# A change to a kernel

A Trainium2 kernel in raw Bass. Each change is traced through the code before it is run; then its result is given, and at the end why.

## The inputs

From the reference program:

~~~python
D_MODEL = 1024
BATCH = 1
SEQ = 256
DEPTH = 2
DEC_BATCH = 8
DEC_SEQ = 16
PAST_LEN = 256
CHUNK = 64
N_A = DEPTH // 2
N_B = DEPTH - N_A
GMLP_BLOCK = 128
D_GATE = 2 * D_MODEL
N_SG = 8
SG_W = D_GATE // N_SG
N_HEADS = 8
NOPE_DIM = 64
ROPE_DIM = 32
V_DIM = 64
Q_RANK = 384
KV_RANK = 256
ROPE_THETA = 10000.0
Q_BLOCK = 128
SCALE = (NOPE_DIM + ROPE_DIM) ** -0.5
N_EGROUPS = 4
EXPERTS_PER_GROUP = 4
N_EXPERTS = N_EGROUPS * EXPERTS_PER_GROUP
TOP_K = 2
D_EXPERT = 512
EPS = 1e-6
NEG = -1e30
kernel_name = 'yoco_gmlp_mla_hmoe_stream_step'
~~~

The reference program's inputs, by name, type and shape:

~~~text
x_prompt: float32 [1, 256, 1024]
x_sample: float32 [8, 16, 1024]
cache_ckv: float32 [8, 256, 256]
cache_krope: float32 [8, 256, 32]
norm_mix: float32 [2, 1024]
norm_ffn: float32 [2, 1024]
gm_w_in: float32 [1, 1024, 4096]
gm_b_in: float32 [1, 4096]
gm_ln_g: float32 [1, 2048]
gm_ln_b: float32 [1, 2048]
gm_w_s: float32 [1, 8, 128, 128]
gm_b_s: float32 [1, 8, 128]
gm_w_out: float32 [1, 2048, 1024]
gm_b_out: float32 [1, 1024]
kv_norm: float32 [1024]
w_dkv: float32 [1024, 288]
kv_a_norm: float32 [256]
k_rope_norm: float32 [32]
w_uk: float32 [256, 8, 64]
w_uv: float32 [256, 8, 64]
k_nope_norm: float32 [64]
w_dq: float32 [1, 1024, 384]
q_a_norm: float32 [1, 384]
w_uq: float32 [1, 384, 8, 96]
q_nope_norm: float32 [1, 64]
q_rope_norm: float32 [1, 32]
w_o: float32 [1, 512, 1024]
moe_w_group: float32 [2, 1024, 4]
moe_b_group: float32 [2, 4]
moe_w_expert: float32 [2, 1024, 16]
moe_b_expert: float32 [2, 16]
moe_w1: float32 [2, 16, 1024, 512]
moe_w3: float32 [2, 16, 1024, 512]
moe_w2: float32 [2, 16, 512, 1024]
~~~

## The kernel

This version passes the check below. Parts that the changes do not touch are left out, as marked.

~~~python
from contextlib import ExitStack
import numpy as np
import concourse.bass as bass
from concourse import mybir
ALU = mybir.AluOpType
ACT = mybir.ActivationFunctionType
AX = mybir.AxisListType
F32 = mybir.dt.float32
F32R = mybir.dt.float32r
I32 = mybir.dt.int32
U32 = mybir.dt.uint32
P = 128
TILES = 3
SAMPLE = 2
TOK = TILES * P
# ... lines 16 to 21 left out
SEQ, DECB, DECS, PAST = 256, 8, 16, 256
# ... lines 23 to 40 left out
SENT = NE - KEPT
# ... lines 42 to 79 left out
def build(nc, A, O):
    top = ExitStack()
    with top:
# ... lines 83 to 100 left out
        ps = top.enter_context(nc.psum_tensor("ps", [P, 8, 512], F32))
# ... lines 102 to 183 left out
        v_mean, v_square, v_ready, h_mixed = map(sem, ["v_mean", "v_square", "v_ready", "h_mixed"])
# ... lines 185 to 261 left out
        def gm_vector(v):
# ... lines 263 to 312 left out
            for t in range(TILES):
# ... lines 314 to 317 left out
                nc.vector.tensor_tensor(h[:, t].rearrange("p (c n) -> p c n", c=2), h[:, t].rearrange("p (c n) -> p c n", c=2),
                                        ps[:, 2 * t:2 * t + 2], ALU.add).then_inc(h_mixed, 1)
                weigh_rows(v, 0, t)
# ... lines 321 to 598 left out
        both = sb("rt_both", [P, 2, TILES, NE], F32, moe)
# ... lines 600 to 607 left out
        hot = sb("rt_hot", [P, 2, TILES, CAP], F32, moe)
        ov = sb("rt_over", [P, 4, NE], F32, moe)
        ovb = sb("rt_over_block", [P, EXTRA, NE], F32, moe)
        ovb2 = sb("rt_over_block2", [P, EXTRA, NE], F32, moe)
        ovt = sb("rt_over_table", [P, 2 * EXTRA + 1], F32, moe)
        ovt_i = sb("rt_over_table_i", [P, 2 * EXTRA + 1], I32, moe)
        kept_hot = sb("rt_kept_hot", [CAP, KEPT, TOK], F32R, moe)
        near = tmp[:, :, 0:KEPT]
        kept = sb("rt_kept", [P, 2, TILES, KEPT], F32, moe)
        kept_w = sb("rt_kept_weight", [P, TILES, KEPT], F32, moe)
        kept_gate = sb("rt_kept_gate", [CAP, KEPT], F32, moe)
        sent_w = sb("rt_sent_weight", [P, 2, TILES], F32, moe)
        back_i = sb("rt_back_i", [P, 2 * TILES], U32, moe)
        moe.close()
        xT_rows = [rows[:, 3], spare[:, 0], rows[:, 3]]
        y_rows = [[rows[:, i] for i in range(4)] + [spare[:, i] for i in range(2)],
                  [raw[:, 0, i * D:(i + 1) * D] for i in range(4)] + [rows[:, i] for i in range(2)]]
        kept_y = low3[0:CAPS[1], 0:2 * D].rearrange("q (e x n) -> q e x n", e=1, x=2)
        SPREAD = [(0, 1), (2, 3), (4, 7)]
        BX, BA, BB, BH, BY, BR = 0, 2, 3, 4, 5, 7
        ROW_BANK = [[0, 2, 4], [2, 4, 0]]
        pad_written = sem("pad_written")
        rt_xn, rt_xT, rt_xTc, rt_logits = sem("rt_xn"), sem("rt_xT"), sem("rt_xTc"), sem("rt_logits")
        rt_exp, rt_picked, rt_rank = sem("rt_expd"), sem("rt_pickd"), sem("rt_rankd")
        rt_hot = sem("rt_hotd")
        rt_dst, rt_table, scattered = sem("rt_dstd"), sem("rt_table"), sem("scattered")
        x_loaded = [sem("x_loaded0"), sem("x_loaded1")]
        xT_done, xh_ready, xl_ready = sem("xT_done"), sem("xh_ready"), sem("xl_ready")
        silu_done, hid_done = sem("silu_done"), sem("hid_done")
        halves = sem("halves_copied")
        hT_done, hh_ready, hl_ready = sem("hT_done"), sem("hh_ready"), sem("hl_ready")
        y_out, y_stored, y_final = sem("y_out"), sem("y_stored"), sem("y_final")
        y_back, combined = [sem(f"y_back{t}") for t in range(TILES)], sem("combined")
        kept_T, kept_low, spread = sem("kept_T"), sem("kept_low"), sem("spread")
        over = [{k: sem(f"over{l}_{k}") for k in ("w", "x", "pe", "act", "hid", "st")} for l in range(2)]
        def at_least(eng, s, n):
            if not isinstance(n, int) or n > 0:
                eng.wait_ge(s, n)
        SLOT = [[2, 3, 4, 5, 0, 1], [0, 3, 4, 5, 1, 2]]
        RAW_BASE = [N_IN // 2 + N_OUT // 2] * 2 + [1] + [0] * 3
        def raw_count(l, slot, q):
            return RAW_BASE[slot] + NE // 2 * l + q + 1
        def w_in_expert(l, name, e):
            w = A[name][l, bass.ds(e, 1)]
            return w.rearrange("o (k p) n -> p (o k) n" if name == "moe_w2" else "o (p k) n -> p (o k) n", p=P)
        def moe_w_view(w, nk):
            return w.rearrange("p (k n) -> p k n", k=nk)
        def moe_sync(sp, l):
            m0, E0, S = M_MOE[l], NE * l, SLOT[l]
            def load(name, e, j, slot):
                if not (isinstance(j, int) and j < 6):
                    sp.wait_ge(w_used, m0 + j - 5)
                sp.dma_start(moe_w_view(w_raw[slot], KE if name == "moe_w2" else KD),
                             w_in_expert(l, name, e)).then_inc(raw_loaded[slot], 16)
            if l == 0:
                sp.wait_ge(utl_ready, PAIRS)
                load("moe_w1", 0, 0, S[0])
                load("moe_w3", 0, 1, S[1])
                sp.wait_ge(stored, V_STORED)
                load("moe_w1", 1, 2, S[2])
                load("moe_w3", 1, 3, S[3])
                sp.wait_ge(w_used, m0 - 1)
                load("moe_w2", 0, 4, S[4])
                sp.wait_ge(w_used, m0)
                load("moe_w1", 2, 5, S[5])
            else:
                sp.wait_ge(at_qTc, TILES)
                load("moe_w1", 0, 0, S[0])
                sp.wait_ge(sm_o, 1)
                load("moe_w3", 0, 1, S[1])
# ... lines 678 to 684 stand in the diff
                    load("moe_w1", e, 3 * e - 1, S[2 if par else 5])
                load("moe_w3", e, 3 * e, S[3 if par else 0])
                load("moe_w2", e - 1, 3 * e + 1, S[4 if par else 1])
            for e in range(2, 5):
                of_expert(e, e % 2)
            with sp.Fori(0, (NE - 6) // 2) as i:
                of_expert(2 * i + 5, 1)
                of_expert(2 * i + 6, 0)
            of_expert(NE - 1, 1)
            load("moe_w2", NE - 1, 3 * NE - 1, S[5])
            if l == 0:
                load_keys_up(sp)
            s, cap = over[l], CAPS[l]
            sp.wait_ge(rt_table, l + 1)
            n_over = sp.value_load(ovt_i[0:1, 2 * EXTRA:2 * EXTRA + 1], min_val=0, max_val=EXTRA)
            sp.sem_inc(s["st"], 16)
            with sp.If(n_over > 0):
                with sp.Fori(0, EXTRA) as i:
                    e = sp.value_load(ovt_i[0:1, bass.ds(i, 1)], min_val=0, max_val=NE - 1)
                    row = sp.value_load(ovt_i[0:1, bass.ds(i + EXTRA, 1)], min_val=0, max_val=SLOTS)
                    sp.wait_ge(y_stored, 16 * (E0 + SENT if l else NE))
                    sp.wait_ge(w_used, m0 + 3 * NE)
                    if l:
                        sp.wait_ge(spread, TILES)
                    at_least(sp, s["st"], 16 * i + 16)
                    sp.dma_start(rows[0:cap, 0, :], xrows[bass.ds(row, cap), :]).then_inc(s["x"], 16)
                    for slot, name in enumerate(("moe_w1", "moe_w3", "moe_w2")):
                        sp.dma_start(moe_w_view(raw[:, slot, :], KE if slot == 2 else KD),
                                     w_in_expert(l, name, e)).then_inc(s["w"], 16)
                    at_least(sp, s["act"], 5 * i + 5)
                    sp.dma_start(yrows[bass.ds(row, cap), :], rows[0:cap, 2, :]).then_inc(s["st"], 16)
                sp.wait_ge(s["st"], 16 * EXTRA + 16)
            if l == 0:
                load_row_weights(sp)
            sp.wait_ge(y_stored, 16 * (E0 + SENT if l else NE))
            sp.sem_inc(y_final, 1)
        def experts(eng, step, after=None):
            for e in range(5):
                step(e, e % 2, e // 2)
                if after and e in after:
                    after[e]()
            with eng.Fori(0, (NE - 6) // 2) as i:
                step(2 * i + 5, 1, i + 2)
                step(2 * i + 6, 0, i + 3)
            step(NE - 1, 1, NE // 2 - 1)
        def is_first(e):
            return isinstance(e, int) and e == 0
        def is_second(e):
            return isinstance(e, int) and e == 1
        def is_last(e):
            return isinstance(e, int) and e == NE - 1
        def moe_pool(g, l):
            cap = CAPS[l]
            if l == 0:
                g.dma_start(xrows[SLOTS:ROWS], A["x_prompt"][0, 0:CAP, :]).then_inc(pad_written, 16)
                g.wait_ge(gm_xn, 2 * TILES)
            g.dma_start(gain[:], A["norm_ffn"][l:l + 1, :].partition_broadcast(P)).then_inc(ld_gain, 16)
            g.wait_ge(rt_dst, l + 1)
            for t in range(TILES):
                for k in range(2):
                    g.indirect_dma_start(xrows[0:SLOTS], bass.IndirectOffsetOnAxis(ap=dst_i[:, TILES * k + t:TILES * k + t + 1], axis=0),
                                         rows[:, t], None).then_inc(scattered, 16)
            g.wait_ge(scattered, 16 * 2 * TILES * (l + 1))
            g.wait_ge(pad_written, 16)
            def load_x(e, par):
                row = g.value_load(first_i[0:1, bass.ds(e, 1)], min_val=0, max_val=SLOTS)
                g.wait_ge(xT_done, NE * l + (2 if isinstance(e, int) and e == 2 else e - 1))
                g.dma_start(rows[0:cap, par, :], xrows[bass.ds(row, cap), :]).then_inc(x_loaded[par], 16)
            for e in range(2, 4):
                load_x(e, e % 2)
# ... lines 755 to 786 left out
        def weigh_rows(v, l, t):
            if t == 0:
                v.wait_ge(ld_gain, 32 + 16 * l)
            v.wait_ge(h_mixed, TILES * l + t + 1)
            nc.vector.tensor_tensor(rows[:, t].rearrange("q (k p) -> q k p", k=KD), by_slice(h[:, t], KD), by_slice(gain[:], KD),
                                    ALU.mult).then_inc(rt_xn, 1)
# ... lines 793 to 883 left out
        def route_scalar(a, l):
            def square(t):
                a.wait_ge(h_mixed, TILES * l + t + 1)
# ... lines 887 to 953 left out
        def x_banks(cap, bank=BX):
            return ps[:, bank:bank + 2, 0:4 * CAP].rearrange("p b (k t) -> p b k t", t=CAP)[:, :, :, 0:cap]
        def h_bank(cap, bank=BH):
# ... lines 957 to 1074 left out
        def moe_vector(v, l):
# ... lines 1076 to 1129 left out
            def keep_rows():
                v.wait_ge(xT_done, E0 + 2)
                own, shape = spot[:, :, SENT:NE], [P, TILES, cap]
                for i in range(KEPT):
                    dve_link(v, nc.vector.tensor_tensor(hot[:, i, :, 0:cap], const[:, C_SLOT:C_SLOT + cap].unsqueeze(1).to_broadcast(shape),
                                                        own[:, :, i].unsqueeze(2).to_broadcast(shape), ALU.is_equal))
                dve_link(v, nc.vector.tensor_scalar(near, own, float(cap), None, ALU.is_le))
# ... lines 1137 to 1338 left out
        UNITS = [(0, 0, HEADS), (1, 0, HEADS // 2), (1, HEADS // 2, HEADS)]
        cTs = sb("at_cache_cT", [P, DECB, 2, KC], F32, at)
        krT = sb("at_krT", [QK, DECB + 1, KC], F32, at)
        psT = sb("at_psT", [P, 2, 4 * P], F32, at)
        new_rinv = sb("at_new_rinv", [P, P], F32, at)
        cTn = sb("at_cTn", [P, 2, P], F32, at)
        cqT = sb("at_cqT", [P, 3, P], F32, at)
        cst = sb("at_cache", [P, 2 * DECB, KVR + ROPE], F32, at)
        w_uk = sb("at_w_uk", [P, 2, HEADS * NOPE], F32, at)
        rinv = sb("at_rinv", [P, DECB, KC], F32, at)
        qa = sb("at_qa", [P, 2, DECB, HEADS * DECS], F32, at)
        sqT = qa[:].rearrange("p s b n -> p s (b n)")
        pcT = sb("at_pcT", [P, 2, HEADS, DECB, DECS], F32, at)
        wukT = pcT[0:QK].rearrange("p s h b q -> p (s h b q)").rearrange("p (h n) -> p h n", h=HEADS)
        gain2 = sb("at_gain", [P, D], F32, at)
        work = sb("at_work", [P, 4, D], F32, at)
        oT = sb("at_oT", [P, 4, TOK], F32, at)
        c_sb = sb("at_c", [P, TILES, KVR + ROPE], F32, at)
        q_sb = sb("at_q", [P, TILES, HEADS, QK], F32, at)
        kr = sb("at_krope", [P, TILES, ROPE], F32, at)
        rot = raw[:, 0, WCOL - 2 * 24 * 16:].rearrange("p (i n c) -> p i n c", i=2, c=ROPE // 2)
        g_kva, g_kr = sb("at_g_kva", [P, KVR], F32, at), sb("at_g_kr", [P, ROPE], F32, at)
        g_qr = sb("at_g_qr", [P, ROPE], F32, at)
        key_ms = gain2[:, 0:DECB * 2 * HEADS].rearrange("p (b n) -> p b n", b=DECB)
        g_qk = sb("at_g_qk", [QK, 3], F32, at)
        ast = sb("at_stat", [P, 64], F32, at)
        qT = sb("at_qT", [QK, 2, HEADS, P], F32, at)
        qTs = gain2[0:QK].rearrange("p (b n) -> p b n", b=DECB)
        turns = sb("at_turns", [P, 4, TILES, ROPE // 2], F32, at)
        kst = sb("at_kstat", [P, 3, HEADS], F32, at)
        kcat = sb("at_kcat", [P, 2, HEADS, QK], F32, at)
        cq_sb = kcat[:].rearrange("p a h n -> p (a h n)")[:, 0:TILES * QR].rearrange("p (t n) -> p t n", t=TILES)
        kTp = raw[0:QK, 1, 0:HEADS * SEQ].rearrange("p (h k) -> p h k", h=HEADS)
        vp = raw[:, 1, HEADS * SEQ:HEADS * SEQ + 2 * HEADS * VD].rearrange("p (t n) -> p t n", t=2)
        q_words = q_sb[:].rearrange("p t h n -> p (t h n)")
        s_sb = q_words[:, 0:DECB * KALL].rearrange("p (b k) -> p b k", b=DECB)
        sst = sb("at_sample_stat", [P, DECB, 3], F32, at)
        rmax = sb("at_rmax", [P, HEADS], F32, at)
        rsum = sb("at_rsum", [P, HEADS], F32, at)
        at.close()
        p_sb, pT = work[:, 0], work[:, 1]
        c_own = work[:, 2:4].rearrange("k a n -> k (a n)").rearrange("k (b r) -> k b r", b=DECB)
        w_dkv = raw[:, 0, 0:KD * (KVR + ROPE)].rearrange("p (k n) -> p k n", k=KD)
        w_dq = raw[:, 2, 0:KD * QR].rearrange("p (k n) -> p k n", k=KD)
        w_uv = raw[:, 1, KD * QR:].rearrange("p (k n) -> p k n", k=2)
        w_uq01 = raw[:, 1, 0:2 * HEADS * QK].rearrange("p (k n) -> p k n", k=2)
        w_uq2 = raw[:, 2, KD * QR:KD * QR + HEADS * QK]
        free0 = KD * (KVR + ROPE)
        cT = raw[:, 0, free0:free0 + 512].rearrange("p (a s t) -> p a s t", a=2, s=2)
        sq = raw[:, 0, free0 + 512:free0 + 1024]
        spread_ms = [psT[:].rearrange("p a n -> p (a n)"), sqT[:, 0]]
        w_o = raw[:, 2, :].rearrange("p (k n) -> p k n", k=4)
        ld_uq, ld_uv = sem("ld_uq"), sem("ld_uv")
        ld_atg, ld_wo = sem("ld_atg"), sem("ld_wo")
        ld_cache = [sem("ld_cache0"), sem("ld_cache1")]
        ch_T, ch_c, ch_K, ch_sq, ch_red, ch_norm = map(sem, ["ch_T", "ch_cd", "ch_K", "ch_sqd", "ch_redd", "ch_normd"])
        ch_spread, ch_turned, ch_rinv = map(sem, ["ch_spreadd", "ch_turned", "ch_rinvd"])
        w_scaled, row_inv, nw_copy = map(sem, ["w_scaledd", "row_invd", "nw_copy"])
        ld_uk = sem("ld_uk")
        qa_done, qa_copied = sem("qa_done"), sem("qa_copied")
        sm_s, sm_max, sm_exp, sm_p, sm_pT, sm_pTc, sm_pc, sm_pcc = map(
            sem, ["sm_s", "sm_maxd", "sm_expd", "sm_p", "sm_pT", "sm_pTc", "sm_pc", "sm_pcc"])
        sm_new, ld_own, own_zeroed = sem("sm_new"), sem("ld_own"), sem("own_zeroed")
        sm_o, pads_zeroed = sem("sm_o"), sem("pads_zeroed")
        at_xT, at_xc, at_proj, at_projc = map(sem, ["at_xTd", "at_xc", "at_proj", "at_projc"])
        at_lat, at_cqT, at_cqTc, at_qd, at_qc = map(
            sem, ["at_lat", "at_cqTd", "at_cqTc", "at_qd", "at_qc"])
        at_qn, at_qT, at_qTc = sem("at_qn"), sem("at_qTd"), sem("at_qTc")
        at_T, at_cTc, at_kv, at_sq, at_red, at_rt = map(sem, ["at_T", "at_cTc", "at_kv", "at_sqd", "at_red", "at_rt"])
        at_v, at_kcat, at_KT, at_kT = sem("at_v"), sem("at_kcatd"), sem("at_KT"), sem("at_kTd")
# ... lines 1409 to 1414 stand in the diff
            n = slice(8 * half, 8 * half + 8)
            sp.dma_start(cst[:, n, 0:KVR], A["cache_ckv"].rearrange("b (t p) r -> p (b t) r", p=P)[:, n]
                         ).then_inc(ld_cache[half], 16)
            sp.dma_start(cst[:, n, KVR:], A["cache_krope"].rearrange("b (t p) r -> p (b t) r", p=P)[:, n]
                         ).then_inc(ld_cache[half], 16)
        def load_keys_up(sp):
            sp.wait_ge(w_used, M_MOE[0] + 3 * NE - 3)
            sp.dma_start(w_uk[:], A["w_uk"].rearrange("(k p) h n -> p k (h n)", p=P)).then_inc(ld_uk, 16)
            load_cached(sp, 0)
            load_cached(sp, 1)
        def load_row_weights(sp):
            sp.wait_ge(w_used, M_MOE[0] + 3 * NE - 5)
            sp.dma_start(w_dq, A["w_dq"][0].rearrange("(p k) n -> p k n", p=P)).then_inc(ld_rows, 16)
            sp.wait_ge(w_used, M_MOE[0] + 3 * NE - 1)
            sp.dma_start(w_dkv, A["w_dkv"].rearrange("(p k) n -> p k n", p=P)).then_inc(ld_rows, 16)
            sp.wait_ge(w_used, M_MOE[0] + 3 * NE)
            up = A["w_uq"][0].rearrange("(p k) h n -> p k (h n)", p=P)
            sp.dma_start(w_uq01, up[:, 0:2]).then_inc(ld_uq, 16)
            sp.dma_start(w_uq2, up[:, 2]).then_inc(ld_uq, 16)
        def at_sync(sp):
            sp.dma_start(w_uv, A["w_uv"].rearrange("(k p) h n -> p k (h n)", p=P)).then_inc(ld_uv, 16)
            sp.wait_ge(at_qd, TILES)
            sp.dma_start(w_o, A["w_o"][0].rearrange("(k p) n -> p k n", p=P)).then_inc(ld_wo, 16)
        def at_pool(g):
            g.wait_ge(combined, TILES)
            g.dma_start(g_kva[:], A["kv_a_norm"].rearrange("(a n) -> a n", a=1).partition_broadcast(P)).then_inc(ld_atg, 16)
            g.dma_start(g_kr[:], A["k_rope_norm"].rearrange("(a n) -> a n", a=1).partition_broadcast(P)).then_inc(ld_atg, 16)
            g.dma_start(g_qr[:], A["q_rope_norm"].partition_broadcast(P)).then_inc(ld_atg, 16)
            g.dma_start(g_qk[0:NOPE, 0:1], A["q_nope_norm"][0].rearrange("(n a) -> n a", a=1),
                        allow_slow_non_contiguous=True).then_inc(ld_atg, 16)
            g.dma_start(g_qk[0:NOPE, 1:2], A["k_nope_norm"].rearrange("(n a) -> n a", a=1),
                        allow_slow_non_contiguous=True).then_inc(ld_atg, 16)
            g.wait_ge(at_lat, 2 * TILES + 1)
            for b in range(DECB):
                g.dma_start(c_own[P - DECS:P, b], c_sb[b * DECS:(b + 1) * DECS, SAMPLE, 0:KVR]).then_inc(ld_own, 16)
            nc.gpsimd.memset(c_own[0:P - DECS], 0.0).then_inc(own_zeroed, 1)
            for t in range(2):
                g.dma_start(O[2][0, t * P:(t + 1) * P, :], c_sb[:, t, 0:KVR]).then_inc(stored, 16)
                g.dma_start(O[3][0, t * P:(t + 1) * P, :], kr[:, t, :]).then_inc(stored, 16)
            g.dma_start(O[4].rearrange("b s r -> (b s) r"), c_sb[:, SAMPLE, 0:KVR]).then_inc(stored, 16)
            g.dma_start(O[5].rearrange("b s r -> (b s) r"), kr[:, SAMPLE, :]).then_inc(stored, 16)
        def rotate(v, x, out, c1, s1, c2, s2, shape):
            half = ROPE // 2
            x1, x2 = x[..., 0:half], x[..., half:ROPE]
            n = 1
            for w in shape[1:-1]:
                n *= w
            r = [rot[:, i, 0:n] if len(shape) == 3 else rot[:, i, 0:n].rearrange("p (t h) c -> p t h c", h=HEADS)
                 for i in range(2)]
            dve_link(v, nc.vector.tensor_tensor(r[0], x1, s1, ALU.mult))
            dve_link(v, nc.vector.tensor_tensor(r[1], x2, s2, ALU.mult))
            dve_link(v, nc.vector.tensor_tensor(out[..., 0:half], x1, c1, ALU.mult))
            dve_link(v, nc.vector.tensor_tensor(out[..., half:ROPE], x2, c2, ALU.mult))
            dve_link(v, nc.vector.tensor_tensor(out[..., 0:half], out[..., 0:half], r[1], ALU.subtract))
            return nc.vector.tensor_tensor(out[..., half:ROPE], out[..., half:ROPE], r[0], ALU.add)
        def at_vector(v):
            v.wait_ge(ld_rows, 32)
            nc.vector.tensor_tensor(w_dq, w_dq, g_in[:, KD:2 * KD].unsqueeze(2).to_broadcast([P, KD, QR]), ALU.mult
                                    ).then_inc(w_scaled, 1)
            nc.vector.tensor_tensor(w_dkv, w_dkv, g_in[:, 0:KD].unsqueeze(2).to_broadcast([P, KD, KVR + ROPE]), ALU.mult
                                    ).then_inc(w_scaled, 1)
            nc.vector.memset(krT[0:NOPE], 0.0).then_inc(pads_zeroed, 1)
            nc.vector.memset(wukT[NOPE:QK], 0.0).then_inc(pads_zeroed, 1)
            key_squares(v, 0)
            key_squares(v, 1)
            for t in range(TILES):
                combine_rows(v, 0, t, wts, combined)
                v.wait_ge(combined, t + 1)
                if t:
                    key_squares(v, t + 1)
                mean_square(v, work[:, 0], h[:, t], stat[:, 0, t:t + 1])
            nc.vector.tensor_scalar(stat[:, 1, 0:TILES], stat[:, 0, 0:TILES], 1.0, EPS, ALU.mult, ALU.add).then_inc(ms_ready, 1)
            roots["rms"] += 1
            v.wait_ge(rms_ready, roots["rms"])
            nc.vector.reciprocal(stat[:, 1, 0:TILES], stat[:, 1, 0:TILES]).then_inc(row_inv, 1)
            key_means(v, 0)
            v.wait_ge(ld_uq, 32)
            nc.vector.tensor_tensor(w_uq01, w_uq01, g_in[:, 2 * KD:2 * KD + 2].unsqueeze(2).to_broadcast([P, 2, HEADS * QK]),
                                    ALU.mult).then_inc(w_scaled, 1)
            nc.vector.tensor_scalar(w_uq2, w_uq2, g_in[:, 2 * KD + 2:2 * KD + 3], None, ALU.mult).then_inc(w_scaled, 1)
            v.wait_ge(ld_atg, 80)
            dve_link(v, nc.vector.memset(g_qk[NOPE:QK, :], 1.0))
            dve_link(v, nc.vector.tensor_tensor(g_qk[0:NOPE, 2:3], g_qk[0:NOPE, 0:1], g_qk[0:NOPE, 1:2], ALU.mult))
            cos3 = const[:, C_COS:C_COS + 48].rearrange("p (t c) -> p t c", t=TILES)
            sin3 = const[:, C_SIN:C_SIN + 48].rearrange("p (t c) -> p t c", t=TILES)
            for i, (turn, a) in enumerate(((cos3, 0), (sin3, 0), (cos3, 16), (sin3, 16))):
                dve_link(v, nc.vector.tensor_tensor(turns[:, i], turn, g_qr[:, a:a + 16].unsqueeze(1).to_broadcast([P, TILES, 16]),
                                                    ALU.mult))
            key_inverses(v, 0)
            for t in range(TILES):
                latent_rows(v, t, cos3, sin3)
            query_rows(v, 0)
            key_squares(v, 4)
            query_rows(v, 1)
            key_squares(v, 5)
            query_rows(v, 2)
            key_squares(v, 6)
            key_squares(v, 7)
            key_means(v, 1)
            key_inverses(v, 1)
            for n in range(TILES):
                key_rows(v, n)
            unit_scores(v, 0)
            v.wait_ge(sm_new, 1)
            v.wait_ge(ch_rinv, 3)
            s_new = s_sb[:, :, KC:]
            new = ps[:, 5, 0:2 * P].rearrange("p (a b k) -> p a b k", a=2, b=DECB)
            dve_link(v, nc.vector.tensor_tensor(s_new, new[:, 0], new_rinv[:].rearrange("p (b k) -> p b k", b=DECB), ALU.mult))
            dve_link(v, nc.vector.tensor_tensor(s_new, s_new, new[:, 1], ALU.add))
            scores(v, 0)
            unit_softmax(v, 0)
            for b in range(DECB):
                if b + 1 < DECB:
                    scores(v, b + 1)
                v.wait_ge(sm_exp, b + 1)
                dve_link(v, nc.vector.reciprocal(sst[:, b, 2:3], sst[:, b, 2:3]))
                nc.vector.tensor_scalar(s_sb[:, b], s_sb[:, b], sst[:, b, 2:3], None, ALU.mult).then_inc(sm_p, 1)
                if b in (1, 5):
                    unit_scores(v, b // 4 + 1)
                if b in (2, 6):
# ... lines 1535 to 1540 stand in the diff
            nc.vector.tensor_copy(oT[0:VD, :, SEQ:], o3[0:VD, :, 0]).then_inc(at_o, 1)
            nc.vector.tensor_copy(oT[VD:P, :, SEQ:], o3[VD:P, :, 1]).then_inc(at_o, 1)
            moe_split_l(v, 1, 0, 0, 0)
# ... lines 1544 to 1551 stand in the diff
        def latent_rows(v, t, cos3, sin3):
            v.wait_ge(at_projc, 2 * t + 2)
            st = ast[:, 3 * t:3 * t + 3]
            c, r = c_sb[:, t, 0:KVR], c_sb[:, t, KVR:]
            mean_square(v, work[:, 0, 0:KVR], c, st[:, 0:1])
            mean_square(v, work[:, 0, 0:ROPE], r, st[:, 1:2])
            mean_square(v, work[:, 0, 0:QR], cq_sb[:, t], st[:, 2:3])
            nc.vector.tensor_scalar(st, st, 1.0, EPS, ALU.mult, ALU.add).then_inc(ms_ready, 1)
            roots["rms"] += 1
            v.wait_ge(rms_ready, roots["rms"])
            nc.vector.reciprocal(st, st).then_inc(row_inv, 1)
            v.wait_ge(row_inv, t + 2)
            nc.vector.scalar_tensor_tensor(c, c, st[:, 0:1], g_kva[:], ALU.mult, ALU.mult).then_inc(at_lat, 1)
            dve_link(v, nc.vector.scalar_tensor_tensor(r, r, st[:, 1:2], g_kr[:], ALU.mult, ALU.mult))
            one = slice(t, t + 1)
            rotate(v, c_sb[:, one, KVR:], kr[:, one], cos3[:, one], sin3[:, one], cos3[:, one], sin3[:, one], [P, 1, 16]
                   ).then_inc(at_lat, 1)
            if t == SAMPLE:
                v.wait_ge(at_lat, 2 * TILES)
                nc.vector.tensor_copy(c_sb[:, SAMPLE, KVR:], kr[:, SAMPLE]).then_inc(at_lat, 1)
        def query_rows(v, t):
            v.wait_ge(at_qc, t + 1)
            q = q_sb[:, t]
            j = work[:, 0, 0:HEADS * QK].rearrange("p (h n) -> p h n", h=HEADS)
            a0 = 9 + 2 * HEADS * t
            nope, rope = ast[:, a0:a0 + HEADS], ast[:, a0 + HEADS:a0 + 2 * HEADS]
            dve_link(v, nc.vector.tensor_tensor(j, q, q, ALU.mult))
            dve_link(v, nc.vector.tensor_reduce(rope, j[:, :, NOPE:QK], AX.X, ALU.add))
            dve_link(v, nc.vector.tensor_reduce(nope, j[:, :, 0:NOPE], AX.X, ALU.add))
            dve_link(v, nc.vector.tensor_scalar(rope, rope, float(NOPE // ROPE), None, ALU.mult))
            both = ast[:, a0:a0 + 2 * HEADS]
            rms_inverse(v, both, both, 1.0 / NOPE)
            dve_link(v, nc.vector.tensor_tensor(q[:, :, NOPE:QK], q[:, :, NOPE:QK],
                                                rope.unsqueeze(2).to_broadcast([P, HEADS, ROPE]), ALU.mult))
            nc.vector.tensor_tensor(q[:, :, 0:NOPE], q[:, :, 0:NOPE], nope.unsqueeze(2).to_broadcast([P, HEADS, NOPE]), ALU.mult
                                    ).then_inc(at_qn, 1)
            shape = [P, HEADS, 16]
            c1, s1, c2, s2 = (turns[:, i, t].unsqueeze(1).to_broadcast(shape) for i in range(4))
            rotate(v, q[:, :, NOPE:QK], q[:, :, NOPE:QK], c1, s1, c2, s2, shape).then_inc(at_qn, 1)
        def key_squares(v, b):
            v.wait_ge(ch_sq, 2 * b + 2)
            nc.vector.tensor_reduce(key_ms[:, b], sqT[:, b % 2].rearrange("p (h d) -> p h d", d=NOPE), AX.X, ALU.add
                                    ).then_inc(ch_red, 1)
        def key_means(v, half):
            v.wait_ge(ch_red, 4 * half + 4)
            x = key_ms[:, 4 * half:4 * half + 4]
            nc.vector.tensor_scalar(x, x, 1.0 / NOPE, EPS, ALU.mult, ALU.add).then_inc(ch_norm, 1)
        def key_inverses(v, half):
            v.wait_ge(ch_norm, 3 * half + 2)
            x = key_ms[:, 4 * half:4 * half + 4]
            nc.vector.reciprocal(x, x).then_inc(ch_norm, 1)
        def scores(v, b):
            v.wait_ge(sm_s, b + 1)
            x = s_sb[:, b, 0:KC]
            dve_link(v, nc.vector.tensor_tensor(x, ps[:, b % 2, 0:KC], rinv[:, b], ALU.mult))
            dve_link(v, nc.vector.tensor_tensor(x, x, ps[:, b % 2, KC:2 * KC], ALU.add))
            dve_link(v, nc.vector.tensor_reduce(sst[:, b, 0:1], s_sb[:, b], AX.X, ALU.max))
            nc.vector.tensor_scalar(sst[:, b, 1:2], sst[:, b, 0:1], -SCALE, None, ALU.mult).then_inc(sm_max, 1)
        def key_rows(v, n):
            k3 = ps[:, K_BANK[n]].rearrange("p (h d) -> p h d", h=HEADS)
            v.wait_ge(at_sq, n + 1)
            nc.vector.tensor_reduce(kst[:, n], sq[:].rearrange("p (h d) -> p h d", h=HEADS), AX.X, ALU.add
                                    ).then_inc(at_red, 1)
            v.wait_ge(at_red, 2 * n + 1)
            nc.vector.tensor_scalar(kst[:, n], kst[:, n], 1.0 / NOPE, EPS, ALU.mult, ALU.add).then_inc(at_red, 1)
            v.wait_ge(at_rt, 2 * n + 1)
            nc.vector.reciprocal(kst[:, n], kst[:, n]).then_inc(at_rt, 1)
            if n == SAMPLE:
                return
            nc.vector.tensor_copy(kcat[:, n, :, NOPE:], kr[:, n].unsqueeze(1).to_broadcast([P, HEADS, ROPE])
# ... lines 1622 to 1629 left out
        def unit_scores(v, u):
# ... lines 1631 to 1641 left out
            own = slice(t * P, (t + 1) * P)
            nc.vector.scalar_tensor_tensor(x[:, :, own], s3[:, :, own], SCALE,
# ... lines 1644 to 1655 left out
        def unit_out(v, u):
# ... lines 1657 to 1661 left out
            nc.vector.tensor_copy(oT[0:VD, pair, t * P:(t + 1) * P], o3[0:VD, :, 0]).then_inc(at_o, 1)
            nc.vector.tensor_copy(oT[VD:P, pair, t * P:(t + 1) * P], o3[VD:P, :, 1]).then_inc(at_o, 1)
        def at_scalar(a):
# ... lines 1665 to 1784 left out
            def sample_latent(b):
                a.wait_ge(sm_pc, b + 1)
                nc.scalar.activation(pcT[:, :, :, b, :], ps[:, 4 + b % 2, 0:2 * P].rearrange("p (s h q) -> p s h q", s=2, h=HEADS),
                                     ACT.Copy).then_inc(sm_pcc, 1)
            for s in range(2):
                a.wait_ge(qa_done, s + 1)
                nc.scalar.activation(qa[:, s].rearrange("p b (h q) -> p h b q", h=HEADS),
                                     ps[:, 2 * s:2 * s + 2].rearrange("p c (h b q) -> p (c h) b q", h=4, b=DECB),
                                     ACT.Copy).then_inc(qa_copied, 1)
# ... lines 1794 to 1860 left out
        def at_tensor(pe):
# ... lines 1862 to 2005 left out
            key_products(5)
            query_products(2)
            key_products(6)
            for n in range(TILES):
                turn_latent(n)
            key_products(7)
            keys_and_values(0)
            keys_and_values(1)
            own_keys()
            turn_inverses(0)
            turn_keys(0)
            turn_keys(1)
            turn_inverses(1)
            pe.wait_ge(ch_spread, 3)
            pe.wait_ge(nw_copy, 2)
            nc.tensor.transpose(ps[:, 1, 0:P], new_rinv[:], ident).then_inc(ch_turned, 1)
            pe.wait_ge(at_qn, 2 * TILES)
            pe.wait_ge(at_kcat, 4)
            for i, t in enumerate(Q_ORDER):
                pe.wait_ge(*((ch_rinv, 3) if i == 0 else (ch_rinv, 2) if i == 1 else (at_kT, NEW)))
                for hh in range(HEADS):
                    last = nc.tensor.transpose(ps[0:QK, 2 * i + hh // 4, (hh % 4) * P:(hh % 4 + 1) * P], q_sb[:, t, hh], ident)
                last.then_inc(at_qT, 1)
            def sample_scores(b):
                if b >= 2:
                    pe.wait_ge(sm_max, b - 1)
                for s in range(2):
                    nc.tensor.matmul(ps[:, b % 2, 0:KC], qa[:, s, b], cTs[:, b, s], start=s == 0, stop=s == 1)
                nc.tensor.matmul(ps[:, b % 2, KC:2 * KC], qTs[:, b], krT[:, b], start=True, stop=True).then_inc(sm_s, 1)
            def new_scores():
                for b in range(DECB):
                    own = slice(b * DECS, (b + 1) * DECS)
                    for s in range(2):
                        nc.tensor.matmul(ps[:, 5, own], qa[:, s, b], cTn[:, s, own], start=s == 0, stop=s == 1)
                    last = nc.tensor.matmul(ps[:, 5, P + b * DECS:P + (b + 1) * DECS], qTs[:, b], krT[:, DECB, own],
                                            start=True, stop=True)
                last.then_inc(sm_new, 1)
            def latent_queries():
                for s in range(2):
                    pe.wait_ge(at_qTc, s + 1)
                    for hh in range(HEADS):
                        last = nc.tensor.matmul(ps[:, 2 * s + hh // 4, (hh % 4) * P:(hh % 4 + 1) * P],
                                                wukT[:, hh, s * P:(s + 1) * P], qTs[:, :, hh * DECS:(hh + 1) * DECS],
                                                start=True, stop=True)
                    last.then_inc(qa_done, 1)
            def unit_products(u):
                t, h0, h1 = UNITS[u]
                n = (t + 1) * P
                if u:
                    pe.wait_ge(at_o, 2 * u)
                for i, hh in enumerate(range(h0, h1)):
                    last = nc.tensor.matmul(ps[:, 6 + i * n // 512, i * n % 512:i * n % 512 + n], qT[:, t, hh], kTp[:, hh, 0:n],
                                            start=True, stop=True)
                last.then_inc(at_sc, 1)
            def unit_turn(u):
                t, h0, h1 = UNITS[u]
                x = unit_view(u, p_sb)
                pe.wait_ge(at_p2, u + 1)
                i = 0
                for c in range(t + 1):
                    for hh in range(h1 - h0):
                        last = nc.tensor.transpose(ps[:, 6 + i // 4, (i % 4) * P:(i % 4 + 1) * P], x[:, hh, c * P:(c + 1) * P], ident)
                        i += 1
                last.then_inc(at_PTx, 1)
            def unit_values(u):
                t, h0, h1 = UNITS[u]
                pe.wait_ge(at_PTc, u + 1)
                for i in range((h1 - h0) // 2):
                    hp = h0 // 2 + i
                    for c in range(t + 1):
# ... lines 2076 to 2081 stand in the diff
            unit_products(0)
            pe.wait_ge(at_qTc, TILES)
            pe.wait_ge(qa_copied, 2)
            new_scores()
            sample_scores(0)
            sample_scores(1)
            unit_turn(0)
            pe.wait_ge(ld_own, 16 * DECB)
            pe.wait_ge(own_zeroed, 1)
            for b in range(DECB):
                if b >= 2:
                    pe.wait_ge(sm_pTc, b - 1)
                pe.wait_ge(sm_p, b + 1)
                for c in range(2):
                    nc.tensor.transpose(ps[:, 2 + b % 2, c * P:(c + 1) * P], s_sb[:, b, c * P:(c + 1) * P], ident)
                nc.tensor.transpose(ps[:, 2 + b % 2, KC:KC + P], s_sb[:, b, KALL - P:KALL], ident).then_inc(sm_pT, 1)
                if b in (3, 7):
                    unit_turn(b // 4 + 1)
                if b in (0, 4):
                    unit_values(b // 4)
                if b + 2 < DECB:
                    sample_scores(b + 2)
                if b >= 2:
                    pe.wait_ge(sm_pcc, b - 1)
                pe.wait_ge(sm_pTc, b + 1)
                for s in range(2):
                    for c in range(3):
                        rows_ = c_own[:, b] if c == 2 else cst[:, 2 * b + c]
                        probs = psT[:, b % 2, c * P:(c + 1) * P]
                        last = nc.tensor.matmul(ps[:, 4 + b % 2, s * P:(s + 1) * P], rows_[:, s * P:(s + 1) * P], probs,
                                                start=c == 0, stop=c == 2)
# ... lines 2113 to 2118 stand in the diff
                for s in range(2):
                    last = nc.tensor.matmul(ps[:, hh // 4, (hh % 4) * P:(hh % 4 + 1) * P],
                                            w_uv[:, s, (hh // 2) * P:(hh // 2 + 1) * P],
# ... lines 2122 to 2128 stand in the diff
                        last = nc.tensor.matmul(ps[:, O_BANK[t] + c], oT[:, k, t * P:(t + 1) * P],
                                                w_o[:, k, c * 512:c * 512 + 512], start=k == 0, stop=k == 3)
                last.then_inc(at_y, 1)
        out_stored = sem("out_stored")
        block = top.enter_context(nc.Block())
        @block.sync
        def _(sp):
            gm_sync(sp)
            moe_sync(sp, 0)
            at_sync(sp)
            moe_sync(sp, 1)
            for t in range(TILES):
                sp.wait_ge(combined, TILES + t + 1)
                out = O[0][0, t * P:(t + 1) * P, :] if t < SAMPLE else O[1].rearrange("b s d -> (b s) d")
                sp.dma_start(out, h[:, t]).then_inc(out_stored, 16)
            sp.wait_ge(out_stored, 16 * TILES)
            sp.wait_ge(stored, LAT_STORED)
        @block.gpsimd
        def _(g):
            gm_pool(g)
            moe_pool(g, 0)
            at_pool(g)
            moe_pool(g, 1)
        @block.scalar
        def _(a):
            gm_scalar(a)
            route_scalar(a, 0)
            moe_scalar(a, 0)
            at_scalar(a)
            route_scalar(a, 1)
            moe_scalar(a, 1)
        @block.vector
        def _(v):
            gm_vector(v)
            route_vector(v, 0)
            moe_vector(v, 0)
            at_vector(v)
            route_vector(v, 1)
            moe_vector(v, 1)
        @block.tensor
        def _(pe):
            gm_tensor(pe)
            route_tensor(pe, 0)
            moe_tensor(pe, 0)
            at_tensor(pe)
            route_tensor(pe, 1)
            moe_tensor(pe, 1)
_INS = ['x_prompt', 'x_sample', 'cache_ckv', 'cache_krope', 'norm_mix', 'norm_ffn', 'gm_w_in', 'gm_b_in', 'gm_ln_g',
        'gm_ln_b', 'gm_w_s', 'gm_b_s', 'gm_w_out', 'gm_b_out', 'kv_norm', 'w_dkv', 'kv_a_norm', 'k_rope_norm', 'w_uk',
        'w_uv', 'k_nope_norm', 'w_dq', 'q_a_norm', 'w_uq', 'q_nope_norm', 'q_rope_norm', 'w_o', 'moe_w_group',
        'moe_b_group', 'moe_w_expert', 'moe_b_expert', 'moe_w1', 'moe_w3', 'moe_w2']
_OUTS = [((1, SEQ, D), 'float32'), ((DECB, DECS, D), 'float32'), ((1, SEQ, KVR), 'float32'),
         ((1, SEQ, ROPE), 'float32'), ((DECB, DECS, KVR), 'float32'), ((DECB, DECS, ROPE), 'float32'),
         ((1, DECB, DECS, DG), 'float32')]
def kernel(**inputs):
    import numpy as _np
    import concourse.bacc as _bacc
    from concourse import mybir as _mybir
    from concourse.bass_utils import run_bass_kernel_spmd as _run
    nc = _bacc.Bacc("TRN2", target_bir_lowering=False, num_devices=1)
    arrays, ins, outs = {}, {}, []
    for name in _INS:
        a = _np.ascontiguousarray(inputs[name])
        arrays[f"in_{name}_dram"] = a
        ins[name] = nc.dram_tensor(f"in_{name}_dram", a.shape, _mybir.dt.from_np(a.dtype), kind="ExternalInput").ap()
    arrays["in_const_dram"] = constants()
    ins["const"] = nc.dram_tensor("in_const_dram", (P, CONST_W), _mybir.dt.float32, kind="ExternalInput").ap()
    for i, (shape, dtype) in enumerate(_OUTS):
        dt = _mybir.dt.from_np(_np.dtype(dtype))
        outs.append(nc.dram_tensor(f"out_{i}_dram", shape, dt, kind="ExternalOutput").ap())
# ... lines 2199 to 2201 left out
~~~

## The check

Each version is built for the chip and then run in the instruction-level simulator with its race detector on. The run must end, and the outputs must be finite and agree with the reference within bounds. A version can fail by a data race, a semaphore race, a deadlock, NaN or inf, wrong values, a read of memory that it has not written, or a refusal by the build. The simulator fills memory that was never written with NaN and refuses most reads of bytes that still belong to an earlier tile. The race detector takes semaphore waits and drains, with what follows from them, as order. Queue order serves between TensorE's matmuls and transposes, except in the row-tile case below; on another engine it does not order a compute instruction's write after an earlier compute instruction's read, whatever the distance. It also counts as data races, when nothing orders them, two engines on one PSUM bank and 32-partition quadrant, reads included; two matmuls from different row tiles of one tiling mode into one bank and quadrant; and two Pool instructions in which different Q7 cores both read or both write the same 16 partitions, the cores being counted from each operand's start partition. A wait on an engine's compute instruction covers its earlier compute instructions. Most reads of SBUF or PSUM bytes last written under another tensor's name are refused, padding included.

## Change 1, to the kernel above

~~~diff
--- before.py
+++ after.py
@@ -678,7 +678,7 @@
                 load("moe_w1", 1, 2, S[2])
                 load("moe_w3", 1, 3, S[3])
                 load("moe_w2", 0, 4, S[4])
-                sp.wait_ge(at_y, TILES)
+                sp.wait_ge(at_y, 4 + TILES - 1)
                 load("moe_w1", 2, 5, S[5])
             def of_expert(e, par):
                 if not (isinstance(e, int) and e == 2):
@@ -1409,6 +1409,10 @@
         at_sc, at_p1, at_e, at_p2, at_PTc, at_pv, at_o = map(
             sem, ["at_sc", "at_p1", "at_e", "at_p2", "at_PTc", "at_pv", "at_o"])
         at_y = sem("at_y")
+        y_added = qa_copied
+        OUT_AT = (1, 2, 3, 5)
+        def out_part(c):
+            return ps[:, 4 + c % 2, 256:512]
         NEW, K_BANK = 2, [2, 0, 3]
         O_BANK, Q_ORDER = ROW_BANK[1], [SAMPLE, 0, 1]
         def load_cached(sp, half):
@@ -1535,6 +1539,13 @@
                     unit_softmax(v, b // 4 + 1)
                 if b in (0, 4):
                     unit_out(v, b // 4)
+                if b - 1 in OUT_AT:
+                    c = OUT_AT.index(b - 1)
+                    v.wait_ge(at_y, c + 1)
+                    if c == 0:
+                        v.wait_ge(qa_copied, 2)
+                    own = h[:, 0, c * 256:c * 256 + 256]
+                    nc.vector.tensor_tensor(own, own, out_part(c), ALU.add).then_inc(y_added, 1)
             unit_out(v, 2)
             v.wait_ge(sm_o, 1)
             o3 = ps[:, 0:2].rearrange("p b (h x q) -> p (b h) x q", h=2, x=2)
@@ -1544,8 +1555,11 @@
             moe_split_l(v, 1, 1, 1, 1)
             v.wait_ge(stored, LAT_STORED)
             dve_link(v, nc.vector.memset(picked[:, TILES].bitcast(F32), 0.0))
-            for t in range(TILES):
-                v.wait_ge(at_y, t + 1)
+            v.wait_ge(y_added, 6)
+            v.sem_inc(h_mixed, 1)
+            weigh_rows(v, 1, 0)
+            for t in range(1, TILES):
+                v.wait_ge(at_y, 4 + t)
                 nc.vector.tensor_tensor(h[:, t].rearrange("p (c n) -> p c n", c=2), h[:, t].rearrange("p (c n) -> p c n", c=2),
                                         ps[:, O_BANK[t]:O_BANK[t] + 2], ALU.add).then_inc(h_mixed, 1)
                 weigh_rows(v, 1, t)
@@ -2076,6 +2090,15 @@
                         last = nc.tensor.matmul(ps[:, 6 + i // 2, (i % 2) * 256:(i % 2) * 256 + 256], vp[:, c, hp * P:(hp + 1) * P],
                                                 pT[:, c * 512 + i * 256:c * 512 + i * 256 + 256], start=c == 0, stop=c == t)
                 last.then_inc(at_pv, 1)
+            def first_rows_out(c):
+                if c == 0:
+                    pe.wait_ge(at_o, 2)
+                    pe.wait_ge(ld_wo, 16)
+                if c >= 2:
+                    pe.wait_ge(y_added, c + 1)
+                for k in range(4):
+                    last = nc.tensor.matmul(out_part(c), oT[:, k, 0:P], w_o[:, k, c * 256:c * 256 + 256], start=k == 0, stop=k == 3)
+                last.then_inc(at_y, 1)
             pe.wait_ge(pads_zeroed, 2)
             latent_queries()
             pe.wait_ge(ch_rinv, 1)
@@ -2113,6 +2136,8 @@
                 last.then_inc(sm_pc, 1)
                 if b in (0, 4):
                     unit_products(b // 4 + 1)
+                if b in OUT_AT:
+                    first_rows_out(OUT_AT.index(b))
             unit_values(2)
             pe.wait_ge(sm_pcc, DECB)
             for hh in range(HEADS):
@@ -2122,7 +2147,7 @@
                                             pcT[:, s, hh].rearrange("p b q -> p (b q)"), start=s == 0, stop=s == 1)
             last.then_inc(sm_o, 1)
             pe.wait_ge(ld_wo, 16)
-            for t in range(TILES):
+            for t in range(1, TILES):
                 pe.wait_ge(at_o, [2, 6, 8][t])
                 for c in range(2):
                     for k in range(4):
~~~

### Trace

1. The hunks in order.
- `moe_sync`, layer 1: the load into slot `S[5]` waits for `at_y` at 6, not 3.
- New names: `y_added` is the semaphore `qa_copied`; `OUT_AT = (1, 2, 3, 5)`; `out_part(c)` is columns 256:512 of PSUM bank `4 + c % 2`.
- `at_vector`, sample loop: at b = 2, 3, 4, 6 VectorE adds `out_part(c)` into `h[:, 0, c*256:c*256+256]` and increments `y_added`.
- `at_vector`, tail: tile 0 becomes a wait on `y_added` at 6, `sem_inc(h_mixed, 1)` and `weigh_rows`; tiles 1 and 2 wait on `at_y` at `4 + t`.
- `at_tensor`: new `first_rows_out(c)`, four matmuls into `out_part(c)`, incrementing `at_y`.
- `at_tensor`, sample loop: the call at b = 1, 2, 3, 5.
- `at_tensor`, tail: the output projection runs for t = 1, 2 only.

2. Counts. `at_y` receives four increments from `first_rows_out` (1 to 4) and two from tiles 1 and 2 (5, 6), all from TensorE, whose matmuls complete in program order according to the Trainium skill, "TensorE: Matmul & The Clock Gate". `4 + TILES - 1` is 6, the last reader of `w_o`. `SLOT[1][5]` is 2 and `w_o = raw[:, 2, :]`, so the overwriting load still follows every read. VectorE's waits at 5 and 6 match tiles 1 and 2.

3. The shared semaphore. ScalarE raises `qa_copied` to 2 with the two `qa` copies. Could VectorE's increments fill TensorE's `pe.wait_ge(qa_copied, 2)`? VectorE's first increment follows `v.wait_ge(at_y, 1)`, which TensorE raises after passing that wait, and follows VectorE's own `v.wait_ge(qa_copied, 2)`. The adds take the value to 3, 4, 5, 6. For c = 2 TensorE waits for 3 (add 0, same columns of bank 4); for c = 3 it waits for 4 (add 1, bank 5). These counts are unambiguous.

4. Banks, trip by trip.

| c | TensorE trip b | bank of `out_part(c)` | bank of that trip's latent matmuls, `4 + b % 2` | VectorE add at b |
|---|---|---|---|---|
| 0 | 1 | 4 | 5 | 2 |
| 1 | 2 | 5 | 4 | 3 |
| 2 | 3 | 4 | 5 | 4 |
| 3 | 5 | 5 | 5 | 6 |

Banks 4 and 5 already have two users. TensorE writes `ps[:, 4 + b % 2, s * P:(s + 1) * P]`, columns 0:256, and ScalarE's `sample_latent(b)` reads `ps[:, 4 + b % 2, 0:2 * P]` after `sm_pc` reaches b + 1. The new columns are disjoint from these, but the Trainium skill, "PSUM — Partial Sum Buffer", states that two engines collide on one bank and quadrant even at different columns and even when both read. All these accesses span 128 partitions.

5. c = 0: is TensorE's write to bank 4 ordered after ScalarE's read for b = 0? In trip 1 the guard `if b >= 2: pe.wait_ge(sm_pcc, b - 1)` is skipped, so no direct wait on `sm_pcc` exists. TensorE does wait on `sm_pTc` at 2 in trip 1, and on `at_o` at 2. Whether ScalarE issues `sample_latent(0)` before the instruction behind that `sm_pTc` count lies in lines 1794 to 1860, which are left out. This pair stays open.

6. c = 0, the reader: VectorE reads bank 4 at its b = 2, after `sm_p` has been raised to 3, after the optional unit work and after `at_y` at 1. On TensorE, trip 2 follows `first_rows_out(0)`. Its waits are `sm_pTc` at 1, `sm_p` at 3, `sm_max` at 3 inside `sample_scores(4)`, `sm_pcc` at 1 and `sm_pTc` at 3. It then writes bank 4, columns 0:256, for b = 2. Does any of these waits cover add 0?
- `sm_p` at 3 comes from the `tensor_scalar` of VectorE's b = 2, which precedes the add.
- `sm_max` at 3 comes from `scores(v, 2)`, issued in VectorE's b = 1.
- `sm_pcc` at 1 is ScalarE's copy for b = 0.
- `sm_pTc` at 3 follows TensorE's transposes for b = 2; its incrementing lines are left out. It would cover the add only if ScalarE first waited on a VectorE count later than the add, such as `sm_max` at 5 from `scores(v, 4)` in VectorE's b = 3. The diff does not touch ScalarE's stream.
- The only wait on `y_added` at 3 stands in `first_rows_out(2)`, at the end of trip 3.

In the other direction, VectorE's add waits on `at_y` at 1 and `qa_copied` at 2, both of which precede trip 2. No printed line orders the VectorE read of bank 4 against TensorE's trip 2 write of bank 4.

7. ScalarE against VectorE on bank 4. `sample_latent(2)` reads bank 4 after `sm_pc` reaches 3, inheriting TensorE's knowledge from step 6. `at_vector` has no wait on `sm_pcc`. Two readers on one bank remain unordered by the printed lines.

8. The last trip, c = 3, does not depend on ScalarE's hidden order. In trip 5 TensorE writes bank 5, executes `last.then_inc(sm_pc, 1)` (value 6), and goes straight to `first_rows_out(3)`. Its one wait is `y_added` at 4, from add 1 in VectorE's b = 3. The increment of `sm_pc` releases `sample_latent(5)`, which reads bank 5, columns 0:256. TensorE meanwhile writes bank 5, columns 256:512. Could `y_added` at 4 imply that read has finished? No: the same value must be reachable before `sm_p` at 6, which trip 5 itself needs, so add 1 precedes `sample_latent(5)`. ScalarE cannot wait for the new matmuls either, since `at_y` has no waiter on ScalarE in the diff. A TensorE write and a ScalarE read share bank 5 with nothing between them.

9. Deadlock before that point? `first_rows_out(0)` needs `at_o` at 2 from `unit_out(v, 0)` in VectorE's b = 0, fed by `unit_values(0)` in TensorE's trip 0. VectorE's b = 2 needs `scores(v, 3)` (`sm_s` at 4, from `sample_scores(3)` in trip 1) and `unit_softmax(v, 1)`, whose products come from trip 0. Add c waits on TensorE's trip b - 1, and TensorE's waits for 3 and 4 come in trips 3 and 5, after `sm_p` at 4 and 6 already imply those adds. The printed waits form no cycle.

10. Remaining places. `start=k == 0` clears written-bits across the bank, but each latent group and each new group is issued whole, so no open sum is cut. `new_scores` uses bank 5, columns 0:256, and VectorE reads it before its loop. `oT[:, k, 0:P]` is covered by `at_o` at 2, unit 0 holding all heads of tile 0. Each add has one PSUM input and 256 fp32 columns. `v.wait_ge(y_added, 6)` precedes `v.sem_inc(h_mixed, 1)`, so value 4 covers all four adds for `weigh_rows` and `square`.

11. Weighing. Counts, values and progress hold. The bank sharing does not. The open pair of step 5 could be met first, then those of steps 6 and 7; the pair of step 8 is unordered on every schedule and follows from printed lines alone. All are conflicts of two engines on one PSUM bank and quadrant. The forecast is a failure by data race on bank 4 or 5.

Verdict before the run: it fails with a data race (chance of passing: 3 in 100).

### Result

The version failed with a data race.

~~~text
PsumBankConflict: PSUM bank conflict (core 0): PE WRITE(ps) and the earlier Activation READ(ps) both use PSUM bank 4, partitions 0-31, and nothing orders them: the earlier instruction is Activation instruction #296 and engine PE is only synchronized with Activation instructions through #295.
Prior Instruction I-1560 : ACT Activation wait:S[sm_pc]>=1 out=[dt.float32@at_pcT_set:[[2048, 128], [128, 16], [1, 16]]] in=[dt.float32@ps_set+2048:[[4096, 128], [1, 256]], 0, 1, 0] func=ActivationFunctionType.Copy  update:S[sm_pcc]++1
Current Instruction I-5919 :  PE Matmult wait:S[ld_wo]>=16 out=[dt.float32@ps_set+2304:[[4096, 128], [1, 256]]] in=[dt.float32@raw_set+8192:[[12288, 128], [1, 256]], dt.float32@at_oT_set:[[1536, 128], [1, 128]]] start_tensor_calc=True stop_tensor_calc=False tile_size=(128, 128) tile_position=(0, 0) 
~~~

## Trying a fix

Step 5's open pair is the fault: Activation #296 is `sample_latent(0)`, reading bank 4 while I-5919, `first_rows_out(0)`, writes columns 256:512; PE knows Activation only through #295. Steps 6, 7 and 8 name the same slip, so the groups need banks 6 and 7, between their unit uses, with `y_added` waits.

~~~diff
--- before.py
+++ after.py
@@ -1411,7 +1411,7 @@
         at_y = sem("at_y")
         y_added = qa_copied
-        OUT_AT = (1, 2, 3, 5)
+        OUT_AT = (2, 6)
         def out_part(c):
-            return ps[:, 4 + c % 2, 256:512]
+            return ps[:, 6 + c % 2, 0:256]
         NEW, K_BANK = 2, [2, 0, 3]
         O_BANK, Q_ORDER = ROW_BANK[1], [SAMPLE, 0, 1]
@@ -1541,10 +1541,10 @@
                     unit_out(v, b // 4)
                 if b - 1 in OUT_AT:
-                    c = OUT_AT.index(b - 1)
-                    v.wait_ge(at_y, c + 1)
-                    if c == 0:
-                        v.wait_ge(qa_copied, 2)
-                    own = h[:, 0, c * 256:c * 256 + 256]
-                    nc.vector.tensor_tensor(own, own, out_part(c), ALU.add).then_inc(y_added, 1)
+                    for c in range(b // 4 * 2, b // 4 * 2 + 2):
+                        v.wait_ge(at_y, c + 1)
+                        if c == 0:
+                            v.wait_ge(qa_copied, 2)
+                        own = h[:, 0, c * 256:c * 256 + 256]
+                        nc.vector.tensor_tensor(own, own, out_part(c), ALU.add).then_inc(y_added, 1)
             unit_out(v, 2)
             v.wait_ge(sm_o, 1)
@@ -2095,6 +2095,4 @@
                     pe.wait_ge(at_o, 2)
                     pe.wait_ge(ld_wo, 16)
-                if c >= 2:
-                    pe.wait_ge(y_added, c + 1)
                 for k in range(4):
                     last = nc.tensor.matmul(out_part(c), oT[:, k, 0:P], w_o[:, k, c * 256:c * 256 + 256], start=k == 0, stop=k == 3)
@@ -2120,4 +2118,5 @@
                 nc.tensor.transpose(ps[:, 2 + b % 2, KC:KC + P], s_sb[:, b, KALL - P:KALL], ident).then_inc(sm_pT, 1)
                 if b in (3, 7):
+                    pe.wait_ge(y_added, 4 + b // 4 * 2)
                     unit_turn(b // 4 + 1)
                 if b in (0, 4):
@@ -2138,5 +2137,6 @@
                     unit_products(b // 4 + 1)
                 if b in OUT_AT:
-                    first_rows_out(OUT_AT.index(b))
+                    for c in range(b // 4 * 2, b // 4 * 2 + 2):
+                        first_rows_out(c)
             unit_values(2)
             pe.wait_ge(sm_pcc, DECB)
~~~

In trips 2 and 6, `sm_p` at 3 and 7 already covers VectorE's `unit_scores` reads of banks 6 and 7. The adds at VectorE's b = 3 and 7 finish before `unit_turn` through `y_added` at 4 and 6, and need no later TensorE work. The main risk is a left-out ScalarE read of the unit scores in PSUM; they are likely read there by VectorE only. Counts still end at 6, so passing is likely. Chance of passing: 85 in 100.

The patched version passed the check.

The run bears out the ordering on banks 6 and 7; the patched version was not run on a chip. The patch cures the fault and gives up the spread over four trips: the groups now run in pairs in trips 2 and 6. "so the groups need banks 6 and 7" is too strong: waits on `sm_pcc` and `y_added` could also order banks 4 and 5. That only VectorE reads the unit scores was a guess at left-out lines. No hunk was tested alone.

## Why change 1 failed

The deciding rule comes from the message and from the Trainium skill, "PSUM — Partial Sum Buffer": two engines on one bank and quadrant must be ordered, even at disjoint columns. Before the change, `if b >= 2: pe.wait_ge(sm_pcc, b - 1)` protected the latent matmuls at each reuse of a bank.

A chip would be harmed when the accesses overlap: that page reports a collision error and mostly wrong data for the reader (not run).

The trace in hindsight. Step 8 decided the forecast, through a pair the run never reported; the reported pair is the one step 5 left open on left-out ScalarE lines. Steps 6 and 7 also rested on left-out lines.

Step 8 is false in "does not depend on ScalarE's hidden order" and in "ScalarE cannot wait for the new matmuls either", and step 11 in "unordered on every schedule and follows from printed lines alone". A ScalarE wait on any later TensorE count, such as `sm_pT` at 7 from trip 6, placed ahead of `sample_latent(5)` would order that read after `first_rows_out(3)`. Those ScalarE lines are left out, so the pair was open. Step 9 holds: `sm_p` at 4 and 6 come from VectorE's b = 3 and b = 5, after adds 0 and 1.

The pairs of steps 6 to 8 were not run separately. The patched version removes them, since `out_part` no longer lies in bank 4 or 5.

To carry over. When a new matmul output is placed in the free columns of a PSUM bank already in use, list every engine that touches that bank and find, trip by trip, the wait that orders each pair of accesses by two engines to one 32-partition quadrant. Check the first trips separately, where a guard such as `if b >= 2` skips the existing wait.
